# A change to a kernel

A Trainium2 kernel in raw Bass for eight cores. Each change is traced through the code before it is run; then its result is given, and at the end why.

## The inputs

From the reference program:

~~~python
D_MODEL = 2048
BATCH = 4
SEQ = 4096
DEPTH = 1
HEAD_DIM = 64
ATTN_WIDTH = D_MODEL // 2
CONV_WIDTH_CH = D_MODEL - ATTN_WIDTH
N_Q_HEADS = ATTN_WIDTH // HEAD_DIM
N_KV_HEADS = 4
GROUP = N_Q_HEADS // N_KV_HEADS
KV_WIDTH = N_KV_HEADS * HEAD_DIM
N_CONV_GROUPS = CONV_WIDTH_CH // HEAD_DIM
CONV_WIDTH = 3
WINDOW = 128
ROT_DIM = HEAD_DIM // 4
ROPE_THETA = 500000.0
D_FF = ((8 * D_MODEL // 3 + 255) // 256) * 256
IN_WIDTH = ATTN_WIDTH + 2 * KV_WIDTH + 3 * CONV_WIDTH_CH
SPLITS = [ATTN_WIDTH,
          ATTN_WIDTH + KV_WIDTH,
          ATTN_WIDTH + 2 * KV_WIDTH,
          ATTN_WIDTH + 2 * KV_WIDTH + CONV_WIDTH_CH,
          ATTN_WIDTH + 2 * KV_WIDTH + 2 * CONV_WIDTH_CH]
ATTN_SCALE = HEAD_DIM ** -0.5
DEEPNORM_ALPHA = (2 * DEPTH) ** 0.25
DEEPNORM_BETA = (8 * DEPTH) ** -0.25
LN_EPS = 1e-5
RMS_EPS = 1e-6
kernel_name = "hymba_conv_swa_sink_deepnorm_layer"
def setup_inputs(seed: int = 0) -> dict:
    key = jax.random.key(seed)
    ks = jax.random.split(key, 16)
    f32 = jnp.float32
    x = jax.random.normal(ks[0], (BATCH, SEQ, D_MODEL), f32)
    offset = jax.random.randint(ks[1], (BATCH, 1), 0, 1024, dtype=jnp.int32)
    positions = (offset + jnp.arange(SEQ, dtype=jnp.int32)[None, :]).astype(jnp.int32)
    w_in = jax.random.normal(ks[2], (DEPTH, D_MODEL, IN_WIDTH), f32) * D_MODEL ** -0.5
    conv_w = jax.random.normal(ks[3], (DEPTH, CONV_WIDTH, CONV_WIDTH_CH), f32) * CONV_WIDTH ** -0.5
    sinks = jax.random.normal(ks[4], (DEPTH, N_Q_HEADS), f32) * 0.5
    g_attn = 1.0 + 0.02 * jax.random.normal(ks[5], (DEPTH, ATTN_WIDTH), f32)
    g_conv = 1.0 + 0.02 * jax.random.normal(ks[6], (DEPTH, CONV_WIDTH_CH), f32)
    w_out = jax.random.normal(ks[7], (DEPTH, D_MODEL, D_MODEL), f32) * (DEEPNORM_BETA * D_MODEL ** -0.5)
    ln1_g = 1.0 + 0.02 * jax.random.normal(ks[8], (DEPTH, D_MODEL), f32)
    ln1_b = 0.02 * jax.random.normal(ks[9], (DEPTH, D_MODEL), f32)
    w_gate = jax.random.normal(ks[10], (DEPTH, D_MODEL, D_FF), f32) * D_MODEL ** -0.5
    w_up = jax.random.normal(ks[11], (DEPTH, D_MODEL, D_FF), f32) * D_MODEL ** -0.5
    w_down = jax.random.normal(ks[12], (DEPTH, D_FF, D_MODEL), f32) * (DEEPNORM_BETA * D_FF ** -0.5)
    ln2_g = 1.0 + 0.02 * jax.random.normal(ks[13], (DEPTH, D_MODEL), f32)
    ln2_b = 0.02 * jax.random.normal(ks[14], (DEPTH, D_MODEL), f32)
    return {"x": x, "positions": positions, "w_in": w_in, "conv_w": conv_w,
            "sinks": sinks, "g_attn": g_attn, "g_conv": g_conv, "w_out": w_out,
            "ln1_g": ln1_g, "ln1_b": ln1_b, "w_gate": w_gate, "w_up": w_up,
            "w_down": w_down, "ln2_g": ln2_g, "ln2_b": ln2_b}
~~~

## The kernel

This version passes the check below. Parts that the changes do not touch are left out, as marked.

~~~python
import numpy as np
import ml_dtypes
import concourse.bass as bass
import concourse.mybir as mybir
from concourse.bass_utils import run_bass_kernel_spmd
F32 = mybir.dt.float32
BF16 = mybir.dt.bfloat16
I32 = mybir.dt.int32
U8 = mybir.dt.uint8
ALU = mybir.AluOpType
AF = mybir.ActivationFunctionType
AX = mybir.AxisListType
D = 2048
DFF = 5632
NTILE = 17
TOK = NTILE * 128
ALPHA = 2.0 ** 0.25
ATTN_SCALE = 0.125
LN_EPS = 1e-5
RMS_EPS = 1e-6
TWO_PI = 6.283185307179586
C1 = 6.28125
C2 = float(np.float32(TWO_PI - C1))
C3 = float(np.float32(TWO_PI - C1 - C2))
NWS = 3
GRAN = 256
def _dsize(dt):
    return {F32: 4, BF16: 2, I32: 4, U8: 1}[dt]
class Op:
    __slots__ = ("eng", "fn", "r", "w", "dma", "inc", "seq")
    def __init__(self, eng, fn, r, w, dma):
        self.eng, self.fn, self.r, self.w, self.dma = eng, fn, r, w, dma
        self.inc = False
        self.seq = 0
class Prog:
    def __init__(self, nc):
        self.nc = nc
        self.ops = []
        self.E = {"pe": nc.tensor, "act": nc.scalar, "dve": nc.vector, "pool": nc.gpsimd, "sp": nc.sync}
    def add(self, eng, fn, r=(), w=(), dma=None):
        rk, wk = {}, {}
        for x in r:
            for k in (x.res if isinstance(x, View) else (x,)):
                rk[k] = True
                if isinstance(k, tuple) and k[0] == "ps":
                    wk[k] = True
        for x in w:
            for k in (x.res if isinstance(x, View) else (x,)):
                wk[k] = True
        self.ops.append(Op(eng, fn, tuple(rk), tuple(wk), dma))
    def emit(self, final_wait_eng="sp"):
# ... lines 52 to 100 left out
        def sem_of(op):
            key = ("dma", op.dma) if op.dma is not None else op.eng
            if key not in sems:
                sems[key] = nc.alloc_semaphore(f"s{len(sems)}")
            return sems[key]
# ... lines 106 to 126 left out
        for key, v in cnt.items():
            if isinstance(key, tuple) and key[0] == "dma":
                fe.wait_ge(sems[key], v)
        self.stats = dict(n_ops=n, n_wait=nwait, n_sems=len(sems))
class View:
    __slots__ = ("ap", "res")
    def __init__(self, ap, res):
        self.ap, self.res = ap, res
def build():
    nc = bass.Bass("TRN2", target_bir_lowering=False)
    pr = Prog(nc)
    def din(name, shape, dt):
        return nc.dram_tensor(name, list(shape), dt, kind="ExternalInput")
# ... lines 140 to 142 left out
    w_qkv = din("w_qkv", [3, 128, 8192], F32)
    w_cbu = din("w_cbu", [8, 128, 6144], F32)
    w_out = din("w_out", [4, 128, 8192], F32)
# ... lines 146 to 148 left out
    gattn_d = din("gattn", [1, 1024], F32)
    ln1g_d = din("ln1g", [1, D], F32)
    ln1b_d = din("ln1b", [1, D], F32)
# ... lines 152 to 155 left out
    out_c = nc.dram_tensor("out_c", [2048, D], F32, kind="ExternalOutput")
    h1_d = nc.dram_tensor("h1_scr", [2048, D], F32, kind="Internal")
    h1T_d = nc.dram_tensor("h1T_scr", [4, 128, 8192], BF16, kind="Internal")
    total = int(nc.sbuf_bytes_remaining) - 64
    slab = nc.alloc_sbuf_tensor("slab", [128, total], U8)
    base = int(nc.lookup_mloc(slab).addr)
    addr = {}
    class Region:
        def __init__(self, lo, hi):
            self.o, self.hi = lo, hi
        def sb(self, name, free, dt):
            al = GRAN if free * _dsize(dt) >= 1024 else 32
            self.o = (self.o + al - 1) // al * al
            h = nc.alloc_sbuf_tensor_at(name, [128, free], dt, offset=base + self.o)
            addr[id(h)] = (self.o, _dsize(dt))
            self.o += free * _dsize(dt)
            assert self.o <= self.hi, (name, self.o, self.hi)
            return h
    R = Region(0, total)
    ident = R.sb("ident", 128, BF16)
    small = R.sb("small", 224, F32)
    wsl = [R.sb(f"w{i}", 8192, BF16) for i in range(NWS)]
    body = R.o
    A = Region(body, total)
    KT = A.sb("KT", 2 * TOK, BF16)
    Vt = A.sb("Vt", NTILE * 260, BF16)
    xT = A.sb("xT", 4 * 2048, BF16)
    a_first = A.o
    qtok = [A.sb(f"qtok{i}", 1024, BF16) for i in range(4)]
    ktok = [A.sb(f"ktok{i}", 256, BF16) for i in range(4)]
    ropeA = [A.sb(f"ropeA{i}", 128, F32) for i in range(2)]
    ropeB = [A.sb(f"ropeB{i}", 128, F32) for i in range(2)]
    qT = A.sb("qT", 8 * 512, BF16)
    mT = A.sb("mT", 16 * 512, BF16)
    gattn = A.sb("gattn", 1024, F32)
    ones = A.sb("ones", 128, BF16)
    masks = A.sb("masks", 512, BF16)
    cf = A.sb("cf", 64, F32)
    expsink = A.sb("expsink", 16, F32)
    cosT = A.sb("cosT", NTILE * 8, F32)
    snT = A.sb("snT", NTILE * 16, F32)
    zh = A.sb("zh", 16, F32)
    xhz = A.sb("xhz", 32, BF16)
    xpA = A.sb("xpA", 2048, F32)
    junk = A.sb("junk", 512, BF16)
    lngb = A.sb("lngb", 2 * 2048, F32)
    xpQ = Region(addr[id(qtok[0])][0], total).sb("xpQ", 2048, F32)
    assert addr[id(qtok[3])][0] == addr[id(qtok[0])][0] + 3 * 2048
    xpT = Region(addr[id(qT)][0], total).sb("xpT", 2048, F32)
    s_lo = A.o
    rows = [A.sb(f"rows{i}", 2048, F32) for i in range(4)]
    h1b = [A.sb(f"h1b{i}", 2048, BF16) for i in range(2)]
    h1Ts = A.sb("h1Ts", 16 * 512, BF16)
    s_hi = A.o
    S = Region(s_lo, s_hi)
    usb = [S.sb(f"usb{i}", 512, F32) for i in range(2)]
    zc = [S.sb(f"zc{i}", 514, F32) for i in range(2)]
    ybuf = [S.sb(f"y{i}", 512, F32) for i in range(2)]
    sq = [S.sb(f"sq{i}", 512, BF16) for i in range(2)]
    obuf = S.sb("obuf", 8 * 512, F32)
    rstd_c = S.sb("rstd_c", 512, F32)
    pT = [S.sb(f"pT{i}", 1024, BF16) for i in range(4)]
    atok = [S.sb(f"atok{i}", 1024, F32) for i in range(2)]
    mtok = [S.sb(f"mtok{i}", 1024, BF16) for i in range(2)]
    xTh = Region(s_hi - 4096 - 32, s_hi).sb("xTh", 2048, BF16)
    P0 = Region(s_lo, s_hi)
    posi = P0.sb("posi", NTILE, I32)
    posf = P0.sb("posf", NTILE, F32)
    NA = NTILE * 8
    alo, ang, kf, rr, rc, mm_ = [P0.sb(n, NA, F32) for n in ("alo", "ang", "kf", "rr", "rc", "mm_")]
    ki = P0.sb("ki", NA, I32)
    F = Region(body, total)
    h1T = F.sb("h1T", 2 * 8192, BF16)
    assert F.o <= a_first, (F.o, a_first)
    sg = F.sb("sg", 512, F32)
    actT = F.sb("actT", 22 * 1024, BF16)
    lngb2 = F.sb("lngb2", 2 * 2048, F32)
    rows2 = [F.sb(f"rowsf{i}", 2048, F32) for i in range(8)]
    ps = nc.alloc_psum_tensor("ps", [128, 8 * 512], F32)
    psb = ps.bitcast(BF16)
    psid = {id(ps): 4, id(psb): 2}
    cache = {}
    def V(t, off, dims, p0=0, npart=128):
        dims = [list(x) for x in dims]
        key = (id(t), off, tuple(map(tuple, dims)))
        res = cache.get(key)
        if res is None:
            starts = [off]
            for st, c in dims[:-1]:
                starts = [s + st * i for s in starts for i in range(c)]
            st, c = dims[-1]
            lo_, hi_ = min(0, st * (c - 1)), max(0, st * (c - 1))
            out = {}
            if id(t) in psid:
                z = psid[id(t)]
                for s in starts:
                    for b in range((s + lo_) * z // 2048, (s + hi_) * z // 2048 + 1):
                        out[("ps", b)] = True
            else:
                a0, z = addr[id(t)]
                for s in starts:
                    for g in range((a0 + (s + lo_) * z) // GRAN, (a0 + (s + hi_ + 1) * z - 1) // GRAN + 1):
                        out[g] = True
            res = cache[key] = tuple(out)
        Fr = t.shape[1]
        return View(bass.AP(t, p0 * Fr + off, [[Fr, npart]] + dims), res)
    def DAP(t, off, dims):
        return bass.AP(t, off, [list(x) for x in dims])
    def PS(b, off=0, n=512):
        return V(ps, b * 512 + off, [[1, n]])
    def sm(o, n=1):
        return V(small, o, [[1, n]])
    def mm(out, lhsT, rhs, start, stop):
        pr.add("pe", lambda e: e.matmul(out.ap, lhsT=lhsT.ap, rhs=rhs.ap, start=start, stop=stop), r=[lhsT, rhs], w=[out])
    def transpose(out, in_):
        idv = V(ident, 0, [[1, 128]])
        pr.add("pe", lambda e: e.transpose(out=out.ap, in_=in_.ap, identity=idv.ap), r=[in_, idv], w=[out])
    def act(out, in_, func, scale=1.0, bias=None, accum=None):
        kw = {}
        r, w = [in_], [out]
        if isinstance(scale, View):
            r.append(scale)
            kw["scale"] = scale.ap
        elif scale != 1.0:
            kw["scale"] = scale
        if bias is not None:
            r.append(bias)
            kw["bias"] = bias.ap
        if accum is not None:
            w.append(accum)
            kw["accum_out"] = accum.ap
        pr.add("act", lambda e: e.activation(out=out.ap, in_=in_.ap, func=func, **kw), r=r, w=w)
    def acopy(out, in_):
        pr.add("act", lambda e: e.copy(out=out.ap, in_=in_.ap), r=[in_], w=[out])
    def tt(out, in0, in1, op):
        pr.add("dve", lambda e: e.tensor_tensor(out=out.ap, in0=in0.ap, in1=in1.ap, op=op), r=[in0, in1], w=[out])
    def ts(out, in0, s1, s2, op0, op1=None):
        r = [in0] + [s for s in (s1, s2) if isinstance(s, View)]
        g = lambda s: s.ap if isinstance(s, View) else s
        if op1 is None:
            pr.add("dve", lambda e: e.tensor_scalar(out=out.ap, in0=in0.ap, scalar1=g(s1), scalar2=None, op0=op0), r=r, w=[out])
        else:
            pr.add("dve", lambda e: e.tensor_scalar(out=out.ap, in0=in0.ap, scalar1=g(s1), scalar2=g(s2), op0=op0, op1=op1), r=r, w=[out])
    def stt(out, in0, s, in1, op0, op1, accum=None):
        r = [in0, in1] + ([s] if isinstance(s, View) else [])
        w = [out] + ([accum] if accum is not None else [])
        sv = s.ap if isinstance(s, View) else s
        kw = {"accum_out": accum.ap} if accum is not None else {}
        pr.add("dve", lambda e: e.scalar_tensor_tensor(out=out.ap, in0=in0.ap, scalar=sv, in1=in1.ap, op0=op0, op1=op1, **kw), r=r, w=w)
    def dcopy(out, in_):
        pr.add("dve", lambda e: e.tensor_copy(out=out.ap, in_=in_.ap), r=[in_], w=[out])
    def memset(out, val):
        pr.add("dve", lambda e: e.memset(out.ap, val), w=[out])
    def load(eng, out, src, key, r=()):
        pr.add(eng, lambda e: e.dma_start(out=out.ap, in_=src), r=r, w=[out], dma=key)
    def store(dst, in_, key, w=()):
        pr.add("sp", lambda e: e.dma_start(out=dst, in_=in_.ap), r=[in_], w=w, dma=key)
    sm_next = [0]
    def smalloc(n=1):
        o = sm_next[0]
        sm_next[0] += n
        assert sm_next[0] <= 224
        return o
    ws_i = [0]
    def next_ws():
        s = ws_i[0] % NWS
        ws_i[0] += 1
        return s
    def wload(src, n):
        s = next_ws()
        load("pool", V(wsl[s], 0, [[1, n]]), src, ("w", s, 0))
        return s
    def wload2(src):
        s = next_ws()
        for h in range(2):
            load("pool", V(wsl[s], h * 4096, [[1, 4096]]), src[:, h * 4096:(h + 1) * 4096], ("w", s, h))
        return s
    def xload(tile):
        if tile == 0:
            load("pool", V(xTh, 0, [[1, 2048]]), xT_c[0, :, :], ("xTh",))
        else:
            i = (tile - 1) % 4
            load("pool", V(xT, i * 2048, [[1, 2048]]), xT_c[tile, :, :], ("xT", i))
    full = lambda t, n: V(t, 0, [[1, n]])
    load("sp", full(posi, NTILE), pos_c.ap(), ("c", "posi"))
    load("sp", full(cf, 64), cf_d.ap(), ("c", "cf"))
    load("sp", full(ident, 128), ident_d.ap(), ("c", "ident"))
    load("sp", full(masks, 512), mask_d.ap(), ("c", "masks"))
    s_kv = next_ws()
    xload(0)
    for i_ in range(4):
        load("pool", V(wsl[s_kv], i_ * 2048, [[1, 2048]]), w_qkv[2, :, i_ * 2048:(i_ + 1) * 2048], ("wkv", i_))
    for t_ in range(1, 5):
        xload(t_)
    memset(full(ones, 128), 1.0)
    memset(V(Vt, 64, [[65, NTILE * 4]]), 1.0)
    EPS_RMS, EPS_LN = sm(smalloc()), sm(smalloc())
    memset(EPS_RMS, RMS_EPS)
    memset(EPS_LN, LN_EPS)
    a1 = lambda t: full(t, NA)
    dcopy(full(posf, NTILE), full(posi, NTILE))
    bcp = V(posf, 0, [[1, NTILE], [0, 8]])
    tt(V(ang, 0, [[8, NTILE], [1, 8]]), bcp, V(cf, 0, [[0, NTILE], [1, 8]]), ALU.mult)
    tt(V(alo, 0, [[8, NTILE], [1, 8]]), bcp, V(cf, 8, [[0, NTILE], [1, 8]]), ALU.mult)
    ts(a1(kf), a1(ang), 1.0 / TWO_PI, None, ALU.mult)
    dcopy(a1(ki), a1(kf))
    dcopy(a1(kf), a1(ki))
    stt(a1(rr), a1(kf), -C1, a1(ang), ALU.mult, ALU.add)
    stt(a1(rr), a1(kf), -C2, a1(rr), ALU.mult, ALU.add)
    stt(a1(rr), a1(kf), -C3, a1(rr), ALU.mult, ALU.add)
    tt(a1(rr), a1(rr), a1(alo), ALU.add)
    def wrap(t):
        ts(a1(mm_), a1(t), float(np.pi), -TWO_PI, ALU.is_gt, ALU.mult)
        tt(a1(t), a1(t), a1(mm_), ALU.add)
        ts(a1(mm_), a1(t), -float(np.pi), TWO_PI, ALU.is_lt, ALU.mult)
        tt(a1(t), a1(t), a1(mm_), ALU.add)
        ts(a1(t), a1(t), 3.1415925, -3.1415925, ALU.min, ALU.max)
# ... lines 373 to 379 left out
    act(full(expsink, 16), V(cf, 48, [[1, 16]]), AF.Exp)
    def ln_stats(o):
        def s1():
            pr.add("dve", lambda e: e.tensor_reduce(out=V(small, o + 8, [[1, 2]]).ap, in_=V(small, o, [[4, 2], [1, 4]]).ap, op=ALU.add, axis=AX.X), r=[sm(o, 8)], w=[sm(o + 8, 2)])
            ts(sm(o + 10), sm(o + 8), -1.0 / D, None, ALU.mult)
            tt(sm(o + 11), sm(o + 10), sm(o + 10), ALU.mult)
            stt(sm(o + 11), sm(o + 9), 1.0 / D, sm(o + 11), ALU.mult, ALU.subtract)
            act(sm(o + 12), sm(o + 11), AF.Ln, bias=EPS_LN)
            act(sm(o + 13), sm(o + 12), AF.Exp, scale=-0.5)
        return s1
    def ln_apply(row, o, gb, half=None):
        lo, n = (0, 2048) if half is None else (half * 1024, 1024)
        def s2():
            rv = V(row, lo, [[1, n]])
            stt(rv, rv, sm(o + 10), V(gb, lo, [[1, n]]), ALU.add, ALU.mult)
            stt(rv, rv, sm(o + 13), V(gb, 2048 + lo, [[1, n]]), ALU.mult, ALU.add)
        return s2
    ln1_o = [smalloc(14) for _ in range(4)]
    att_o = smalloc(2 * 8 + 4 * 3)
    def ln1_tail(p, t, banks):
        hb = h1b[t % 2]
        def cast():
            store(h1_d[(4 * p + t) * 128:(4 * p + t + 1) * 128, :], full(rows[t], 2048), ("h1", t), w=[("dh1", 4 * p + t)])
            acopy(full(hb, 2048), full(rows[t], 2048))
        def tr():
            b0, b1 = (nb8(), nb8()) if p == 3 else banks
            for c in range(16):
                b = b0 if c < 8 else b1
                transpose(V(psb, b * 1024 + (c % 8) * 128, [[1, 128]]), V(hb, c * 128, [[1, 128]]))
            acopy(V(h1Ts, t * 128, [[512, 8], [1, 128]]), V(psb, b0 * 1024, [[128, 8], [1, 128]]))
            dcopy(V(h1Ts, 8 * 512 + t * 128, [[512, 8], [1, 128]]), V(psb, b1 * 1024, [[128, 8], [1, 128]]))
            if t == 3:
                store(h1T_d[p, :, :], full(h1Ts, 8192), ("h1Ts",), w=[("dh1T", p)])
        return cast, tr
    bank = [0]
    def nb8():
        b = bank[0] % 8
        bank[0] += 1
        return b
    def h1T_load(b_):
        for th in range(2):
            load("sp", V(h1T, th * 8192, [[1, 8192]]), h1T_d[2 * b_ + th, :, :], ("h1T", th), r=[("dh1T", 2 * b_ + th)])
    bg = {}
    def run_bg(point):
        for f in bg.pop(point, ()):
            f()
    wq = {}
    wq[2] = s_kv
    for p in range(4):
        tiles = ([0] if p == 0 else []) + [1 + 4 * p + i for i in range(4)]
        rot = [4, 5, 6, 7]
        ri = [0]
        def nb():
            b = rot[ri[0] % 4]
            ri[0] += 1
            return b
        def xcol(tile, c):
            if tile == 0:
                return V(xTh, c * 128, [[1, 128]])
            return V(xT, ((tile - 1) % 4) * 2048 + c * 128, [[1, 128]])
        def rope(b, tile, nh, dst, dst_dims, i):
            if nh == 8:
                hd = [[64, 8]]
                bc = lambda t_, o_, inner: V(t_, o_, [[0, 8]] + inner)
                tmp = lambda t_: V(t_, 0, [[16, 8], [1, 16]])
                tmp3 = lambda t_: V(t_, 0, [[16, 8], [8, 2], [1, 8]])
            else:
                hd = [[64, 4]]
                bc = lambda t_, o_, inner: V(t_, o_, [[0, 4]] + inner)
                tmp = lambda t_: V(t_, 0, [[16, 4], [1, 16]])
                tmp3 = lambda t_: V(t_, 0, [[16, 4], [8, 2], [1, 8]])
            tt(tmp3(ropeA[i]), V(ps, b * 512, hd + [[8, 2], [1, 8]]), bc(cosT, tile * 8, [[0, 2], [1, 8]]), ALU.mult)
            tt(tmp3(ropeB[i]), V(ps, b * 512 + 8, hd + [[-8, 2], [1, 8]]), bc(snT, tile * 16, [[8, 2], [1, 8]]), ALU.mult)
            tt(V(dst[0], dst[1], dst_dims), tmp(ropeA[i]) if nh == 8 else V(ropeA[i], 0, [[32, 2], [16, 2], [1, 16]]),
               tmp(ropeB[i]) if nh == 8 else V(ropeB[i], 0, [[32, 2], [16, 2], [1, 16]]), ALU.add)
        def qkv_group(cg, tile):
            s = wq[cg]
            b = nb()
            for c in range(16):
                mm(PS(b), xcol(tile, c), V(wsl[s], c * 512, [[1, 512]]), c == 0, c == 15)
            i = (tile + cg) % 2
            tl = (tile - 1) % 4
            if cg < 2:
                q = qtok[tl]
                acopy(V(q, cg * 64 + 16, [[128, 8], [1, 48]]), V(ps, b * 512 + 16, [[64, 8], [1, 48]]))
                rope(b, tile, 8, (q, cg * 64), [[128, 8], [1, 16]], i)
            else:
                kt = ktok[tl]
                acopy(V(kt, 16, [[64, 2], [128, 2], [1, 48]]), V(ps, b * 512 + 16, [[128, 2], [64, 2], [1, 48]]))
                acopy(V(Vt, tile * 260, [[65, 4], [1, 64]]), V(ps, b * 512 + 256, [[64, 4], [1, 64]]))
                rope(b, tile, 4, (kt, 0), [[64, 2], [128, 2], [1, 16]], i)
        def k_tr(tile):
            tl = (tile - 1) % 4
            b = nb()
            for c in range(2):
                transpose(V(psb, b * 1024 + c * 128, [[1, 128]]), V(ktok[tl], c * 128, [[1, 128]]))
            dcopy(V(KT, tile * 128, [[TOK, 2], [1, 128]]), V(psb, b * 1024, [[128, 2], [1, 128]]))
        def q_tr(tile):
            tl = (tile - 1) % 4
            b = nb()
            for j in range(8):
                transpose(V(psb, b * 1024 + j * 128, [[1, 128]]), V(qtok[tl], j * 128, [[1, 128]]))
            acopy(V(qT, tl * 128, [[512, 8], [1, 128]]), V(psb, b * 1024, [[128, 8], [1, 128]]))
        def att_scores(a):
            t, c = a // 2, a % 2
            gp = 4 * p + t
            mko = 256 if (p == 0 and t == 0) else 0
            for ci, tile in ((0, gp), (1, gp + 1)):
                for kk in range(2):
                    mm(PS(2 * kk + ci), V(KT, c * TOK + tile * 128, [[1, 128]], p0=64 * kk, npart=64),
                       V(qT, 4 * c * 512 + t * 128, [[512, 4], [1, 128]], p0=64 * kk, npart=64), True, True)
            for kk in range(2):
                buf = pT[(2 * a + kk) % 4]
                act(full(buf, 1024), V(ps, 2 * kk * 512, [[1, 1024]]), AF.Exp, scale=ATTN_SCALE)
                pr_v = V(buf, 0, [[512, 2], [128, 4], [1, 128]])
                tt(pr_v, pr_v, V(masks, mko, [[128, 2], [0, 4], [1, 128]]), ALU.mult)
        def att_pv(a):
            t, c = a // 2, a % 2
            gp = 4 * p + t
            for kk in range(2):
                kv = c + 2 * kk
                buf = pT[(2 * a + kk) % 4]
                for g in range(4):
                    for ci, tile in ((0, gp), (1, gp + 1)):
                        mm(PS(2 * kk, g * 65, 65), V(buf, ci * 512 + g * 128, [[1, 128]]), V(Vt, tile * 260 + kv * 65, [[1, 65]]), ci == 0, ci == 1)
            at = atok[t % 2]
            so = att_o + 16 + (t % 4) * 3
            for kk in range(2):
                kv = c + 2 * kk
                do = att_o + 8 * kk
                tt(sm(do, 4), V(ps, 2 * kk * 512 + 64, [[65, 4]]), V(expsink, 4 * kv, [[1, 4]]), ALU.add)
                pr.add("dve", lambda e, do=do: e.reciprocal(out=sm(do + 4, 4).ap, in_=sm(do, 4).ap), r=[sm(do, 4)], w=[sm(do + 4, 4)])
                tt(V(at, kv * 256, [[64, 4], [1, 64]]), V(ps, 2 * kk * 512, [[65, 4], [1, 64]]), V(small, do + 4, [[1, 4], [0, 64]]), ALU.mult)
            sqv = V(at, c * 256, [[512, 2], [1, 256]])
            act(V(junk, 0, [[256, 2], [1, 256]]), sqv, AF.Square, accum=sm(so + c))
        def att_norm(t):
            so = att_o + 16 + (t % 4) * 3
            tt(sm(so + 2), sm(so), sm(so + 1), ALU.add)
            act(sm(so + 2), sm(so + 2), AF.Ln, scale=1.0 / 1024.0, bias=EPS_RMS)
            act(sm(so + 2), sm(so + 2), AF.Exp, scale=-0.5)
            stt(full(mtok[t % 2], 1024), full(atok[t % 2], 1024), sm(so + 2), full(gattn, 1024), ALU.mult, ALU.mult)
        def att_mt(t):
            for j in range(8):
                transpose(V(psb, 3 * 1024 + j * 128, [[1, 128]]), V(mtok[t % 2], j * 128, [[1, 128]]))
            acopy(V(mT, t * 128, [[512, 8], [1, 128]]), V(psb, 3 * 1024, [[128, 8], [1, 128]]))
        def conv_mm(s, g, b):
            for c in range(16):
                mm(PS(b), V(wsl[s], c * 384 + g * 128, [[1, 128]]), V(xT, c * 128, [[2048, 4], [1, 128]]), c == 0, c == 15)
        def conv_halo(s):
            for g, off in ((0, 0), (2, 2)):
                for c in range(16):
                    mm(PS(1, off, 2), V(wsl[s], c * 384 + g * 128, [[1, 128]]), V(xhz, c * 2, [[1, 2]]), c == 0, c == 15)
        qn = [0]
        def q_step(cg, tile):
            qkv_group(cg, tile)
            run_bg(qn[0])
            qn[0] += 1
        if p == 0:
            dcopy(V(xhz, 0, [[2, 16], [1, 2]]), V(xTh, 126, [[128, 16], [1, 2]]))
            wq[0] = wload2(w_qkv[0, :, :])
            wq[1] = wload2(w_qkv[1, :, :])
        own = tiles[-4:]
        for i, tile in enumerate(tiles):
            q_step(2, tile)
            if i >= 2:
                k_tr(tiles[i - 2])
        cbu = {}
        cbu[0] = wload(w_cbu[0, :, :], 6144)
        q_step(0, own[0])
        k_tr(own[2])
        q_step(0, own[1])
        k_tr(own[3])
        for tile in own[2:]:
            q_step(0, tile)
        cbu[1] = wload(w_cbu[1, :, :], 6144)
        q_step(1, own[0])
        q_step(1, own[1])
        q_tr(own[0])
        q_step(1, own[2])
        att_scores(0)
        q_tr(own[1])
        q_step(1, own[3])
        cbu[2] = wload(w_cbu[2, :, :], 6144)
        att_pv(0)
        q_tr(own[2])
        if p == 0:
            load("sp", full(gattn, 1024), DAP(gattn_d, 0, [[0, 128], [1, 1024]]), ("c", "gattn"))
            load("sp", V(lngb, 0, [[1, 2048]]), DAP(ln1g_d, 0, [[0, 128], [1, D]]), ("lng", 0))
            load("sp", V(lngb, 2048, [[1, 2048]]), DAP(ln1b_d, 0, [[0, 128], [1, D]]), ("lng", 1))
        def xpl(dt):
            dst, key = ((xpA, 0), (xpQ, 1), (xpT, 2), (xpA, 0))[dt]
            r0 = (1 + 4 * p) * 128
            load("sp", V(dst, 0, [[512, 4], [1, 512]]), DAP(x_c, r0 * D + dt * 512, [[D, 128], [128 * D, 4], [1, 512]]), ("xp", key))
        xpl(0)
        wo = {}
        BS = 7
        for u in range(8):
            s = cbu[u]
            zs = u % 2
            a = u + 1
            if a < 8:
                att_scores(a)
            conv_mm(s, 0, 4)
            if u == 0:
                q_tr_late = own[3]
                b_save = rot
                tl = (q_tr_late - 1) % 4
                for j in range(8):
                    transpose(V(psb, 7 * 1024 + j * 128, [[1, 128]]), V(qtok[tl], j * 128, [[1, 128]]))
                acopy(V(qT, tl * 128, [[512, 8], [1, 128]]), V(psb, 7 * 1024, [[128, 8], [1, 128]]))
            conv_mm(s, 2, 5)
            if p == 0:
                conv_halo(s)
            acopy(full(usb[zs], 512), PS(5))
            if p == 0:
                o_uh = att_o
                uh = V(rstd_c, 2 * u, [[1, 2]])
                acopy(uh, PS(1, 2, 2))
                tt(V(zc[zs], 0, [[1, 2]]), PS(1, 0, 2), uh, ALU.mult)
            else:
                dcopy(V(zc[zs], 0, [[1, 2]]), V(zh, 2 * u, [[1, 2]]))
            if u == 1:
                xpl(1)
            elif u == 7:
                xpl(2)
            if a < 8:
                att_pv(a)
            if u in (1, 3, 5, 7):
                att_mt(u // 2)
            if u >= 1:
                mm(PS(BS), full(ones, 128), full(sq[(u - 1) % 2], 512), u == 1, False)
            tt(V(zc[zs], 2, [[1, 512]]), PS(4), full(usb[zs], 512), ALU.mult)
            act(full(ybuf[zs], 512), V(zc[zs], 2, [[1, 512]]), AF.Copy, scale=V(cf, 16 + 3 * u + 2, [[1, 1]]))
            dcopy(V(zh, 2 * u, [[1, 2]]), V(zc[zs], 512, [[1, 2]]))
            stt(full(ybuf[zs], 512), V(zc[zs], 1, [[1, 512]]), V(cf, 16 + 3 * u + 1, [[1, 1]]), full(ybuf[zs], 512), ALU.mult, ALU.add)
            stt(full(ybuf[zs], 512), V(zc[zs], 0, [[1, 512]]), V(cf, 16 + 3 * u, [[1, 1]]), full(ybuf[zs], 512), ALU.mult, ALU.add)
            if a < 8 and a % 2 == 1:
                att_norm(a // 2)
            conv_mm(s, 1, 6)
            if u + 3 < 8:
                cbu[u + 3] = wload(w_cbu[u + 3, :, :], 6144)
            elif u + 3 - 8 < 3:
                d_ = u + 3 - 8
                wo[d_] = wload2(w_out[d_, :, :])
            ob = V(obuf, u * 512, [[1, 512]])
            tt(ob, PS(6), full(ybuf[zs], 512), ALU.mult)
            act(full(sq[zs], 512), ob, AF.Square)
        if p < 3:
            for i in range(4):
                xload(1 + 4 * (p + 1) + i)
        else:
            h1T_load(0)
        def og(dt, t, b, lo):
            for c in range(8 * lo, 8 * lo + 8):
                mm(PS(b), V(mT, c * 512 + t * 128, [[1, 128]]), V(wsl[wo[dt]], c * 512, [[1, 512]]), c == 0, c == 15)
        order = [(dt, t) for dt in range(4) for t in range(4)]
        lead = {}
        for k in range(5):
            lead[k] = k
            og(order[k][0], order[k][1], k, 0)
            if k == 0:
                mm(PS(BS), full(ones, 128), full(sq[1], 512), False, True)
        act(full(rstd_c, 512), PS(BS), AF.Ln, scale=1.0 / 1024.0, bias=EPS_RMS)
        act(full(rstd_c, 512), full(rstd_c, 512), AF.Exp, scale=-0.5)
        for j in range(8):
            stt(V(mT, (8 + j) * 512, [[1, 512]]), V(obuf, j * 512, [[1, 512]]), V(cf, 40 + j, [[1, 1]]), full(rstd_c, 512), ALU.mult, ALU.mult)
        def o_evac(k, b):
            dt, t = order[k]
            o = ln1_o[t]
            rv = V(rows[t], dt * 512, [[1, 512]])
            stt(rv, V((xpA, xpQ, xpT, xpA)[dt], t * 512, [[1, 512]]), ALPHA, PS(b), ALU.mult, ALU.add, accum=sm(o + dt))
            act(full(junk, 512), rv, AF.Square, accum=sm(o + 4 + dt))
        bseq = [5, 6, 7, 0, 1, 2, 3, 4]
        for k, (dt, t) in enumerate(order):
            if k < 5:
                b = k
            else:
                b = bseq[(k - 5) % 8]
                og(dt, t, b, 0)
            og(dt, t, b, 1)
            if k == 3:
                wo[3] = wload2(w_out[3, :, :])
            elif k in (7, 11, 15) and p < 3:
                cg = {7: 2, 11: 0, 15: 1}[k]
                wq[cg] = wload2(w_qkv[cg, :, :])
            o_evac(k, b)
            if k == 3:
                xpl(3)
            if k >= 13:
                ln_stats(ln1_o[k - 13])()
        ln_stats(ln1_o[3])()
        bg = {}
        for t in range(4):
            cast, tr = ln1_tail(p, t, ((0, 1), (2, 3))[t % 2])
            bg.setdefault(2 * t, []).append(ln_apply(rows[t], ln1_o[t], lngb, 0))
            bg.setdefault(2 * t + 1, []).extend([ln_apply(rows[t], ln1_o[t], lngb, 1), cast])
            bg.setdefault(2 * t + 3, []).append(tr)
    ln2_o = [smalloc(14) for _ in range(8)]
    load_seq = []
    for b_ in range(2):
        for hf in range(2):
            load_seq += [("gu", hf * 11 + i) for i in range(11)]
            load_seq += [("dn", hf * 2 + pc, dt) for dt in range(3 if b_ + hf == 2 else 4) for pc in range(2)]
    lpos = [0]
    slot_of = {}
    def ensure(n):
        while lpos[0] < min(n, len(load_seq)):
            k = load_seq[lpos[0]]
            if k[0] == "gu":
                slot_of[lpos[0]] = wload(w_gu[k[1], :, :], 8192)
            else:
                slot_of[lpos[0]] = wload(w_down[k[1], k[2], :, :], 5632)
            lpos[0] += 1
    use = [0]
    def take():
        i = use[0]
        use[0] += 1
        ensure(i + NWS)
        return slot_of[i]
    todo = []
    gn = [0]
    def ln2_full(b_, t):
        def f1():
            ln_stats(ln2_o[t])()
            ln_apply(rows2[t], ln2_o[t], lngb2)()
            r0 = (8 * b_ + t) * 128
            store(out_c[r0:r0 + 128, :], full(rows2[t], 2048), ("out", t))
        return f1
    def rows_load(b_, t):
        r0 = (8 * b_ + t) * 128
        load("sp", full(rows2[t], 2048), h1_d[r0:r0 + 128, :], ("rows2", t), r=[("dh1", 8 * b_ + t)])
    for b_ in range(2):
        for hf in range(2):
            for fp in range(11):
                s = take()
                for i in range(2):
                    f = 2 * fp + i
                    for th in range(2):
                        bg_, bu_ = nb8(), nb8()
                        for gi, bb in ((0, bg_), (1, bu_)):
                            for c in range(16):
                                mm(PS(bb), V(wsl[s], c * 512 + gi * 256 + i * 128, [[1, 128]]), V(h1T, th * 8192 + c * 512, [[1, 512]]), c == 0, c == 15)
                        act(full(sg, 512), PS(bg_), AF.Silu)
                        tt(V(actT, f * 1024 + th * 512, [[1, 512]]), PS(bu_), full(sg, 512), ALU.mult)
                        if b_ == 0 and hf == 0:
                            run_bg(gn[0])
                        gn[0] += 1
                    if b_ == 0 and hf == 0 and f == 4:
                        load("sp", V(lngb2, 0, [[1, 2048]]), DAP(ln2g_d, 0, [[0, 128], [1, D]]), ("lng2", 0))
                        load("sp", V(lngb2, 2048, [[1, 2048]]), DAP(ln2b_d, 0, [[0, 128], [1, D]]), ("lng2", 1))
                        for t in range(8):
                            rows_load(0, t)
                    if b_ == 1 and hf == 0 and f >= 1 and todo:
                        t = todo.pop(0)
                        ln2_full(0, t)()
                        if t >= 2:
                            rows_load(1, t - 2)
                        if t == 7:
                            rows_load(1, 6)
                            rows_load(1, 7)
            if hf == 1 and b_ == 0:
                h1T_load(1)
            final = b_ == 1 and hf == 1
            def dn(b, w, w0, pc, t):
                for k in range(11):
                    mm(PS(b), V(actT, (pc * 11 + k) * 1024 + t * 128, [[1, 128]]), V(w, w0 + k * 512, [[1, 512]]), pc == 0 and k == 0, pc == 1 and k == 10)
            def d_evac(b, dt, t):
                rv = V(rows2[t], dt * 512, [[1, 512]])
                if hf == 0:
                    stt(rv, rv, ALPHA, PS(b), ALU.mult, ALU.add)
                else:
                    stt(rv, rv, 1.0, PS(b), ALU.mult, ALU.add, accum=sm(ln2_o[t] + dt))
                    act(full(sg, 512), rv, AF.Square, accum=sm(ln2_o[t] + 4 + dt))
            for dt in range(2 if final else 4):
                bks = [nb8() for _ in range(8)]
                for pc in range(2):
                    s = take()
                    for t in range(8):
                        dn(bks[t], wsl[s], 0, pc, t)
                        if pc == 1:
                            d_evac(bks[t], dt, t)
                if final and dt == 0:
                    for pc in range(2):
                        load("pool", V(h1T, pc * 8192, [[1, 5632]]), w_down[2 + pc, 3, :, :], ("wl", pc))
            if final:
                s0, s1 = take(), take()
                for t in range(8):
                    for dt, ws_ in ((2, ((wsl[s0], 0), (wsl[s1], 0))), (3, ((h1T, 0), (h1T, 8192)))):
                        b = nb8()
                        for pc in range(2):
                            dn(b, ws_[pc][0], ws_[pc][1], pc, t)
                        d_evac(b, dt, t)
                    ln2_full(1, t)()
            if hf == 1 and b_ == 0:
                todo = list(range(8))
    pr.emit()
    return nc, pr
def _host_consts():
    bf = ml_dtypes.bfloat16
    ident = np.eye(128, dtype=np.float32).astype(bf)
    k = np.arange(128)[:, None]
    q = np.arange(128)[None, :]
    maskp = (k > q).astype(np.float32).astype(bf)
    maskc = (k <= q).astype(np.float32).astype(bf)
    inv64 = 500000.0 ** (-np.arange(0, 16, 2, dtype=np.float64) / 16.0)
    hi = inv64.astype(np.float32)
    lo = (inv64 - hi.astype(np.float64)).astype(np.float32)
    invf = np.broadcast_to(np.concatenate([hi, lo])[None, :], (128, 16)).copy()
    return ident, maskp, maskc, invf
_CACHE = {}
def make_in_maps(x, positions, w_in, conv_w, sinks, g_attn, g_conv, w_out, ln1_g, ln1_b, w_gate, w_up, w_down, ln2_g, ln2_b, cores=range(8)):
    ident, maskp, maskc, invf = _host_consts()
    f = lambda a: np.ascontiguousarray(np.asarray(a, dtype=np.float32))
# ... lines 793 to 795 left out
    qkv = f(wi[:, :1536].reshape(16, 128, 3, 512).transpose(2, 1, 0, 3)).reshape(3, 128, 8192)
    cbu = f(wi[:, 1536:].reshape(16, 128, 3, 8, 128).transpose(3, 1, 0, 2, 4)).reshape(8, 128, 6144)
    wo = f(np.asarray(w_out[0]).reshape(16, 128, 4, 512).transpose(2, 1, 0, 3)).reshape(4, 128, 8192)
# ... lines 799 to 828 left out
def kernel(**inputs):
    if "nc" not in _CACHE:
        _CACHE["nc"] = build()[0]
    nc = _CACHE["nc"]
    maps = make_in_maps(**inputs)
    res = run_bass_kernel_spmd(nc, maps, core_ids=list(range(8)))
    out = np.empty((4, 4096, D), np.float32)
    for core in range(8):
        b, half = core // 2, core % 2
        out[b, half * 2048:(half + 1) * 2048] = np.asarray(res.results[core]["out_c"])
    return out
~~~

## The check

Each version is built for the chip and then run in the instruction-level simulator with its race detector on. The run must end, and the outputs must be finite and agree with the reference within bounds. A version can fail by a data race, a semaphore race, a deadlock, NaN or inf, wrong values, a read of memory that it has not written, or a refusal by the build. The simulator fills memory that was never written with NaN and refuses most reads of bytes that still belong to an earlier tile.

## Change 1, to the kernel above

~~~diff
--- before.py
+++ after.py
@@ -177,48 +177,56 @@
     wsl = [R.sb(f"w{i}", 8192, BF16) for i in range(NWS)]
     body = R.o
     A = Region(body, total)
-    KT = A.sb("KT", 2 * TOK, BF16)
-    Vt = A.sb("Vt", NTILE * 260, BF16)
+    KT = A.sb("KT", 2 * 640, BF16)
+    Vt = A.sb("Vt", 5 * 260, BF16)
     xT = A.sb("xT", 4 * 2048, BF16)
-    a_first = A.o
-    qtok = [A.sb(f"qtok{i}", 1024, BF16) for i in range(4)]
     ktok = [A.sb(f"ktok{i}", 256, BF16) for i in range(4)]
+    rope_lo = (A.o + GRAN - 1) // GRAN * GRAN
+    A.o = rope_lo
     ropeA = [A.sb(f"ropeA{i}", 128, F32) for i in range(2)]
     ropeB = [A.sb(f"ropeB{i}", 128, F32) for i in range(2)]
-    qT = A.sb("qT", 8 * 512, BF16)
-    mT = A.sb("mT", 16 * 512, BF16)
     gattn = A.sb("gattn", 1024, F32)
-    ones = A.sb("ones", 128, BF16)
     masks = A.sb("masks", 512, BF16)
-    cf = A.sb("cf", 64, F32)
-    expsink = A.sb("expsink", 16, F32)
     cosT = A.sb("cosT", NTILE * 8, F32)
     snT = A.sb("snT", NTILE * 16, F32)
     zh = A.sb("zh", 16, F32)
     xhz = A.sb("xhz", 32, BF16)
-    xpA = A.sb("xpA", 2048, F32)
+    expsink = A.sb("expsink", 16, F32)
+    A.o = max(A.o, body + 4 * 8192)
+    wsl.append(A.sb("w3", 8192, BF16))
+    qtok = [A.sb(f"qtok{i}", 1024, BF16) for i in range(4)]
+    qT = A.sb("qT", 8 * 512, BF16)
+    mT = A.sb("mT", 16 * 512, BF16)
+    ones = A.sb("ones", 128, BF16)
+    cf = A.sb("cf", 64, F32)
     junk = A.sb("junk", 512, BF16)
     lngb = A.sb("lngb", 2 * 2048, F32)
-    xpQ = Region(addr[id(qtok[0])][0], total).sb("xpQ", 2048, F32)
+    xpA = A.sb("xpA", 2048, F32)
+    at_ = lambda t: Region(addr[id(t)][0], total)
+    xpQ = at_(qtok[0]).sb("xpQ", 2048, F32)
     assert addr[id(qtok[3])][0] == addr[id(qtok[0])][0] + 3 * 2048
-    xpT = Region(addr[id(qT)][0], total).sb("xpT", 2048, F32)
+    xpT = at_(qT).sb("xpT", 2048, F32)
+    h1Ts = at_(mT).sb("h1Ts", 16 * 512, BF16)
     s_lo = A.o
     rows = [A.sb(f"rows{i}", 2048, F32) for i in range(4)]
+    b_lo = A.o
     h1b = [A.sb(f"h1b{i}", 2048, BF16) for i in range(2)]
-    h1Ts = A.sb("h1Ts", 16 * 512, BF16)
-    s_hi = A.o
-    S = Region(s_lo, s_hi)
+    xpB = at_(h1b[0]).sb("xpB", 2048, F32)
+    S = Region(s_lo, b_lo)
+    atok = [S.sb(f"atok{i}", 1024, F32) for i in range(2)]
+    pT = [S.sb(f"pT{i}", 1024, BF16) for i in range(4)]
+    mtok = [S.sb(f"mtok{i}", 1024, BF16) for i in range(2)]
+    zc = [S.sb(f"zc{i}", 514, F32) for i in range(2)]
+    sq = [S.sb(f"sq{i}", 512, BF16) for i in range(2)]
+    rstd_c = S.sb("rstd_c", 512, F32)
+    obuf = [S.sb("ob0", 512, F32), Region(rope_lo, rope_lo + 2048).sb("ob1", 512, F32)]
+    S = Region(b_lo, total)
     usb = [S.sb(f"usb{i}", 512, F32) for i in range(2)]
-    zc = [S.sb(f"zc{i}", 514, F32) for i in range(2)]
     ybuf = [S.sb(f"y{i}", 512, F32) for i in range(2)]
-    sq = [S.sb(f"sq{i}", 512, BF16) for i in range(2)]
-    obuf = S.sb("obuf", 8 * 512, F32)
-    rstd_c = S.sb("rstd_c", 512, F32)
-    pT = [S.sb(f"pT{i}", 1024, BF16) for i in range(4)]
-    atok = [S.sb(f"atok{i}", 1024, F32) for i in range(2)]
-    mtok = [S.sb(f"mtok{i}", 1024, BF16) for i in range(2)]
-    xTh = Region(s_hi - 4096 - 32, s_hi).sb("xTh", 2048, BF16)
-    P0 = Region(s_lo, s_hi)
+    obuf += [S.sb(f"ob{i}", 512, F32) for i in range(2, 8)]
+    s_hi = S.o
+    xTh = Region(s_hi - 4096, s_hi).sb("xTh", 2048, BF16)
+    P0 = Region(s_lo, b_lo)
     posi = P0.sb("posi", NTILE, I32)
     posf = P0.sb("posf", NTILE, F32)
     NA = NTILE * 8
@@ -226,7 +234,7 @@
     ki = P0.sb("ki", NA, I32)
     F = Region(body, total)
     h1T = F.sb("h1T", 2 * 8192, BF16)
-    assert F.o <= a_first, (F.o, a_first)
+    assert F.o <= addr[id(wsl[3])][0]
     sg = F.sb("sg", 512, F32)
     actT = F.sb("actT", 22 * 1024, BF16)
     lngb2 = F.sb("lngb2", 2 * 2048, F32)
@@ -316,19 +324,30 @@
         sm_next[0] += n
         assert sm_next[0] <= 224
         return o
+    ab_seq = [(w_, i) for p in range(4) for w_, n in (("qkv", 3), ("cbu", 8), ("out", 4)) for i in ((2, 0, 1) if w_ == "qkv" else range(n))]
+    ab_n = [0, 0]
+    def ab_load():
+        i = ab_n[0]
+        ab_n[0] += 1
+        if i >= len(ab_seq):
+            return
+        w_, k = ab_seq[i]
+        src = {"qkv": w_qkv, "cbu": w_cbu, "out": w_out}[w_][k, :, :]
+        n = 6144 if w_ == "cbu" else 8192
+        s = i % 4
+        parts = 4 if i == 0 else (1 if w_ == "cbu" else 2)
+        for h in range(parts):
+            m = n // parts
+            load("pool", V(wsl[s], h * m, [[1, m]]), src[:, h * m:(h + 1) * m], ("w", s, h))
+    def ab_take():
+        i = ab_n[1]
+        ab_n[1] += 1
+        return i % 4
     ws_i = [0]
-    def next_ws():
+    def wload(src, n):
         s = ws_i[0] % NWS
         ws_i[0] += 1
-        return s
-    def wload(src, n):
-        s = next_ws()
         load("pool", V(wsl[s], 0, [[1, n]]), src, ("w", s, 0))
-        return s
-    def wload2(src):
-        s = next_ws()
-        for h in range(2):
-            load("pool", V(wsl[s], h * 4096, [[1, 4096]]), src[:, h * 4096:(h + 1) * 4096], ("w", s, h))
         return s
     def xload(tile):
         if tile == 0:
@@ -341,14 +360,14 @@
     load("sp", full(cf, 64), cf_d.ap(), ("c", "cf"))
     load("sp", full(ident, 128), ident_d.ap(), ("c", "ident"))
     load("sp", full(masks, 512), mask_d.ap(), ("c", "masks"))
-    s_kv = next_ws()
     xload(0)
-    for i_ in range(4):
-        load("pool", V(wsl[s_kv], i_ * 2048, [[1, 2048]]), w_qkv[2, :, i_ * 2048:(i_ + 1) * 2048], ("wkv", i_))
+    ab_load()
     for t_ in range(1, 5):
         xload(t_)
+    for _ in range(3):
+        ab_load()
     memset(full(ones, 128), 1.0)
-    memset(V(Vt, 64, [[65, NTILE * 4]]), 1.0)
+    memset(V(Vt, 64, [[65, 20]]), 1.0)
     EPS_RMS, EPS_LN = sm(smalloc()), sm(smalloc())
     memset(EPS_RMS, RMS_EPS)
     memset(EPS_LN, LN_EPS)
@@ -424,7 +443,6 @@
         for f in bg.pop(point, ()):
             f()
     wq = {}
-    wq[2] = s_kv
     for p in range(4):
         tiles = ([0] if p == 0 else []) + [1 + 4 * p + i for i in range(4)]
         rot = [4, 5, 6, 7]
@@ -466,14 +484,14 @@
             else:
                 kt = ktok[tl]
                 acopy(V(kt, 16, [[64, 2], [128, 2], [1, 48]]), V(ps, b * 512 + 16, [[128, 2], [64, 2], [1, 48]]))
-                acopy(V(Vt, tile * 260, [[65, 4], [1, 64]]), V(ps, b * 512 + 256, [[64, 4], [1, 64]]))
+                acopy(V(Vt, tile % 5 * 260, [[65, 4], [1, 64]]), V(ps, b * 512 + 256, [[64, 4], [1, 64]]))
                 rope(b, tile, 4, (kt, 0), [[64, 2], [128, 2], [1, 16]], i)
         def k_tr(tile):
             tl = (tile - 1) % 4
             b = nb()
             for c in range(2):
                 transpose(V(psb, b * 1024 + c * 128, [[1, 128]]), V(ktok[tl], c * 128, [[1, 128]]))
-            dcopy(V(KT, tile * 128, [[TOK, 2], [1, 128]]), V(psb, b * 1024, [[128, 2], [1, 128]]))
+            dcopy(V(KT, tile % 5 * 128, [[640, 2], [1, 128]]), V(psb, b * 1024, [[128, 2], [1, 128]]))
         def q_tr(tile):
             tl = (tile - 1) % 4
             b = nb()
@@ -486,7 +504,7 @@
             mko = 256 if (p == 0 and t == 0) else 0
             for ci, tile in ((0, gp), (1, gp + 1)):
                 for kk in range(2):
-                    mm(PS(2 * kk + ci), V(KT, c * TOK + tile * 128, [[1, 128]], p0=64 * kk, npart=64),
+                    mm(PS(2 * kk + ci), V(KT, c * 640 + tile % 5 * 128, [[1, 128]], p0=64 * kk, npart=64),
                        V(qT, 4 * c * 512 + t * 128, [[512, 4], [1, 128]], p0=64 * kk, npart=64), True, True)
             for kk in range(2):
                 buf = pT[(2 * a + kk) % 4]
@@ -501,7 +519,7 @@
                 buf = pT[(2 * a + kk) % 4]
                 for g in range(4):
                     for ci, tile in ((0, gp), (1, gp + 1)):
-                        mm(PS(2 * kk, g * 65, 65), V(buf, ci * 512 + g * 128, [[1, 128]]), V(Vt, tile * 260 + kv * 65, [[1, 65]]), ci == 0, ci == 1)
+                        mm(PS(2 * kk, g * 65, 65), V(buf, ci * 512 + g * 128, [[1, 128]]), V(Vt, tile % 5 * 260 + kv * 65, [[1, 65]]), ci == 0, ci == 1)
             at = atok[t % 2]
             so = att_o + 16 + (t % 4) * 3
             for kk in range(2):
@@ -536,22 +554,22 @@
             qn[0] += 1
         if p == 0:
             dcopy(V(xhz, 0, [[2, 16], [1, 2]]), V(xTh, 126, [[128, 16], [1, 2]]))
-            wq[0] = wload2(w_qkv[0, :, :])
-            wq[1] = wload2(w_qkv[1, :, :])
         own = tiles[-4:]
+        wq[2] = ab_take()
         for i, tile in enumerate(tiles):
             q_step(2, tile)
             if i >= 2:
                 k_tr(tiles[i - 2])
-        cbu = {}
-        cbu[0] = wload(w_cbu[0, :, :], 6144)
+        ab_load()
+        wq[0] = ab_take()
         q_step(0, own[0])
         k_tr(own[2])
         q_step(0, own[1])
         k_tr(own[3])
         for tile in own[2:]:
             q_step(0, tile)
-        cbu[1] = wload(w_cbu[1, :, :], 6144)
+        ab_load()
+        wq[1] = ab_take()
         q_step(1, own[0])
         q_step(1, own[1])
         q_tr(own[0])
@@ -559,28 +577,28 @@
         att_scores(0)
         q_tr(own[1])
         q_step(1, own[3])
-        cbu[2] = wload(w_cbu[2, :, :], 6144)
+        ab_load()
         att_pv(0)
         q_tr(own[2])
         if p == 0:
-            load("sp", full(gattn, 1024), DAP(gattn_d, 0, [[0, 128], [1, 1024]]), ("c", "gattn"))
-            load("sp", V(lngb, 0, [[1, 2048]]), DAP(ln1g_d, 0, [[0, 128], [1, D]]), ("lng", 0))
-            load("sp", V(lngb, 2048, [[1, 2048]]), DAP(ln1b_d, 0, [[0, 128], [1, D]]), ("lng", 1))
+            behind = [V(wsl[wq[1]], 4096, [[1, 4096]])]
+            load("sp", full(gattn, 1024), DAP(gattn_d, 0, [[0, 128], [1, 1024]]), ("c", "gattn"), r=behind)
         def xpl(dt):
-            dst, key = ((xpA, 0), (xpQ, 1), (xpT, 2), (xpA, 0))[dt]
+            dst, key = ((xpA, 0), (xpQ, 1), (xpT, 2), (xpB, 3))[dt]
             r0 = (1 + 4 * p) * 128
             load("sp", V(dst, 0, [[512, 4], [1, 512]]), DAP(x_c, r0 * D + dt * 512, [[D, 128], [128 * D, 4], [1, 512]]), ("xp", key))
-        xpl(0)
-        wo = {}
+        if p > 0:
+            xpl(0)
         BS = 7
         for u in range(8):
-            s = cbu[u]
+            s = ab_take()
             zs = u % 2
             a = u + 1
-            if a < 8:
+            if 0 < u < 7:
                 att_scores(a)
             conv_mm(s, 0, 4)
             if u == 0:
+                att_scores(a)
                 q_tr_late = own[3]
                 b_save = rot
                 tl = (q_tr_late - 1) % 4
@@ -600,6 +618,10 @@
                 dcopy(V(zc[zs], 0, [[1, 2]]), V(zh, 2 * u, [[1, 2]]))
             if u == 1:
                 xpl(1)
+            elif u == 3 and p == 0:
+                load("sp", V(lngb, 0, [[1, 2048]]), DAP(ln1g_d, 0, [[0, 128], [1, D]]), ("lng", 0))
+                load("sp", V(lngb, 2048, [[1, 2048]]), DAP(ln1b_d, 0, [[0, 128], [1, D]]), ("lng", 1))
+                xpl(0)
             elif u == 7:
                 xpl(2)
             if a < 8:
@@ -616,19 +638,15 @@
             if a < 8 and a % 2 == 1:
                 att_norm(a // 2)
             conv_mm(s, 1, 6)
-            if u + 3 < 8:
-                cbu[u + 3] = wload(w_cbu[u + 3, :, :], 6144)
-            elif u + 3 - 8 < 3:
-                d_ = u + 3 - 8
-                wo[d_] = wload2(w_out[d_, :, :])
-            ob = V(obuf, u * 512, [[1, 512]])
+            ab_load()
+            ob = full(obuf[u], 512)
             tt(ob, PS(6), full(ybuf[zs], 512), ALU.mult)
             act(full(sq[zs], 512), ob, AF.Square)
         if p < 3:
             for i in range(4):
                 xload(1 + 4 * (p + 1) + i)
-        else:
-            h1T_load(0)
+        xpl(3)
+        wo = [ab_take() for _ in range(4)]
         def og(dt, t, b, lo):
             for c in range(8 * lo, 8 * lo + 8):
                 mm(PS(b), V(mT, c * 512 + t * 128, [[1, 128]]), V(wsl[wo[dt]], c * 512, [[1, 512]]), c == 0, c == 15)
@@ -642,12 +660,14 @@
         act(full(rstd_c, 512), PS(BS), AF.Ln, scale=1.0 / 1024.0, bias=EPS_RMS)
         act(full(rstd_c, 512), full(rstd_c, 512), AF.Exp, scale=-0.5)
         for j in range(8):
-            stt(V(mT, (8 + j) * 512, [[1, 512]]), V(obuf, j * 512, [[1, 512]]), V(cf, 40 + j, [[1, 1]]), full(rstd_c, 512), ALU.mult, ALU.mult)
+            stt(V(mT, (8 + j) * 512, [[1, 512]]), full(obuf[j], 512), V(cf, 40 + j, [[1, 1]]), full(rstd_c, 512), ALU.mult, ALU.mult)
+        if p == 3:
+            h1T_load(0)
         def o_evac(k, b):
             dt, t = order[k]
             o = ln1_o[t]
             rv = V(rows[t], dt * 512, [[1, 512]])
-            stt(rv, V((xpA, xpQ, xpT, xpA)[dt], t * 512, [[1, 512]]), ALPHA, PS(b), ALU.mult, ALU.add, accum=sm(o + dt))
+            stt(rv, V((xpA, xpQ, xpT, xpB)[dt], t * 512, [[1, 512]]), ALPHA, PS(b), ALU.mult, ALU.add, accum=sm(o + dt))
             act(full(junk, 512), rv, AF.Square, accum=sm(o + 4 + dt))
         bseq = [5, 6, 7, 0, 1, 2, 3, 4]
         for k, (dt, t) in enumerate(order):
@@ -657,14 +677,9 @@
                 b = bseq[(k - 5) % 8]
                 og(dt, t, b, 0)
             og(dt, t, b, 1)
-            if k == 3:
-                wo[3] = wload2(w_out[3, :, :])
-            elif k in (7, 11, 15) and p < 3:
-                cg = {7: 2, 11: 0, 15: 1}[k]
-                wq[cg] = wload2(w_qkv[cg, :, :])
+            if t == 3:
+                ab_load()
             o_evac(k, b)
-            if k == 3:
-                xpl(3)
             if k >= 13:
                 ln_stats(ln1_o[k - 13])()
         ln_stats(ln1_o[3])()
@@ -673,7 +688,7 @@
             cast, tr = ln1_tail(p, t, ((0, 1), (2, 3))[t % 2])
             bg.setdefault(2 * t, []).append(ln_apply(rows[t], ln1_o[t], lngb, 0))
             bg.setdefault(2 * t + 1, []).extend([ln_apply(rows[t], ln1_o[t], lngb, 1), cast])
-            bg.setdefault(2 * t + 3, []).append(tr)
+            bg.setdefault(2 * t + 4, []).append(tr)
     ln2_o = [smalloc(14) for _ in range(8)]
     load_seq = []
     for b_ in range(2):
@@ -698,6 +713,9 @@
         return slot_of[i]
     todo = []
     gn = [0]
+    def ln2_half(t, h):
+        ln_apply(rows2[t], ln2_o[t], lngb2, h)()
+        store(out_c[(8 + t) * 128:(9 + t) * 128, h * 1024:(h + 1) * 1024], V(rows2[t], h * 1024, [[1, 1024]]), ("outh", t, h))
     def ln2_full(b_, t):
         def f1():
             ln_stats(ln2_o[t])()
@@ -724,7 +742,7 @@
                         if b_ == 0 and hf == 0:
                             run_bg(gn[0])
                         gn[0] += 1
-                    if b_ == 0 and hf == 0 and f == 4:
+                    if b_ == 0 and hf == 0 and f == 6:
                         load("sp", V(lngb2, 0, [[1, 2048]]), DAP(ln2g_d, 0, [[0, 128], [1, D]]), ("lng2", 0))
                         load("sp", V(lngb2, 2048, [[1, 2048]]), DAP(ln2b_d, 0, [[0, 128], [1, D]]), ("lng2", 1))
                         for t in range(8):
@@ -769,7 +787,13 @@
                         for pc in range(2):
                             dn(b, ws_[pc][0], ws_[pc][1], pc, t)
                         d_evac(b, dt, t)
-                    ln2_full(1, t)()
+                        if dt == 2 and t > 0:
+                            ln_stats(ln2_o[t - 1])()
+                            ln2_half(t - 1, 0)
+                            ln2_half(t - 1, 1)
+                ln_stats(ln2_o[7])()
+                ln2_half(7, 0)
+                ln2_half(7, 1)
             if hf == 1 and b_ == 0:
                 todo = list(range(8))
     pr.emit()
~~~

### Trace

1. Hunks, in order.
 - Layout: `KT` and `Vt` shrink to five tiles. A fourth weight slot `w3` is added. `h1Ts` aliases `mT`, and `xpB` aliases `h1b`. The S buffers are split over `rows` and the space after `b_lo`. `obuf` becomes eight tensors, with `ob1` over the rope scratch.
 - Assert on `F.o` against `w3`.
 - `ab_load`/`ab_take` replace `next_ws`/`wload2`; `wload` keeps its own counter.
 - Prologue: four loads; the `Vt` memset takes 20 columns.
 - `tile % 5` in the K/V writes and reads.
 - Pass body: `ab_*` calls, the `behind` read, moved `xpl`, `lngb` and `att_scores(1)`.
 - `h1T_load(0)` moves after the `mT` scaling; dt 3 reads `xpB`.
 - `tr` moves to point `2*t+4`, the lngb2/rows2 loads to f == 6.
 - Final tail: `ln2_half` with 16 DMA keys.

2. Space, in bytes from `body` (50432, a multiple of 256). KT 0-2560, Vt to 5160, xT 5376-21760, ktok to 23808 (= `rope_lo`, 93*256), rope to 25856, gattn to 29952, masks to 30976, cosT to 31520, snT 31744-32832, zh, xhz and expsink to 33024. So `w3` is 33024-49408, qtok to 57600, qT to 65792, mT to 82176, ones and cf to 82688, junk to 83712, lngb to 100096, xpA to 108288 = `s_lo`. rows end at 141056 = `b_lo`, h1b at 149248. usb and ybuf fill 141056-149248; ob2-ob7 end at 161536. The S part inside rows ends at 31232 of 32768. F is unchanged and ends at 161792, above 161536, so the unchanged F extent sets the need. `F.o` = 32768 after h1T is below 33024, so the assert holds.

3. Do the aliases escape dependency tracking? `V` derives granules from addresses (`addr[id(h)] = (self.o, ...)`), so aliased tensors yield the same keys. The body of `emit` is left out; its inputs are right. What remains is whether program order overwrites a live value.

4. K/V ring. Pass 0 writes tiles 0-4 in slots 0-4. Pass 1 writes tiles 5-8 in slots 0-3 and needs tile 4, in slot 4. Pass 3 writes 13-16 in slots 3,4,0,1 and needs tile 12, in slot 2. The slot left unwritten is always the halo. The memset's last index is 64+65*19 = 1299 of 1300, and V copies write only 64 of each 65 columns, so the ones survive.

5. Weight ring. Can a load land before the last read of its slot? Loads 0-3 come in the prologue. Load 4 (slot 0) follows all `q_step(2, ...)`, load 5 follows the cg 0 steps, load 6 follows `q_step(1, own[3])`. In trip u, `s = ab_take()` is item 3+u, and after `conv_mm(s, 1, 6)` load 7+u goes to the same slot: u=0 item 3 then 7, u=4 item 7 then 11, u=7 item 10 then 14. `wo` is items 11-14. At t == 3 of each dt, after `og(dt, t, b, 1)`, load 15+dt reuses that slot; the early lead of k=4 reads only wo[1], which is released at k=7. Pass 1 takes item 15, qkv[2], as `ab_seq` orders. At item 60 `ab_load` returns. Each take follows its load.

6. Do the DMA semaphores of a slot mix loads? The keys are `("w", s, h)`. A reload of a key overlaps the earlier region, whose matmul reads waited for the earlier load. Keys h=2,3 are used once. The Trainium skill warns of two DMAs in flight on one semaphore; here the reload's write dependency keeps them apart. `behind` names slot 2 after load 6 was added: the gattn DMA waits for load 6 and the older qkv half, both earlier in order. It delays, without a cycle. The printed dependencies all point backwards.

7. `h1Ts` over `mT`. In pass p+1, `tr` writes at points 4, 6, 8, 10 and the store follows at 10; passes 1-3 have 12 points (0-11). The previous pass's `mT` reads are over, and the first new `mT` write is `att_mt(0)` at u=1. Closed.

8. `h1b`: cast t at 2t+1, `tr` t at 2t+4, cast t+2 at 2t+5, so each buffer is read before reuse. usb (same bytes) is first written at u=0, after point 11. `xpl(3)` comes after trip 7's last ybuf read, and `o_evac` reads xpB from k=12; the next cast comes later. Closed.

9. `rows` under atok, pT, mtok, zc, sq, rstd_c and ob0. The old rows are last read at point 7; pT is first written after point 10. At the end of the pass, the first rows write is `o_evac(0)`, after `mm(PS(BS)...sq[1])` and after the loop that reads obuf and rstd_c. atok is last read in `att_norm(3)` at u=6, mtok in `att_mt(3)` at u=7. ob1 is written at u=1, after the last rope of the pass, and read before the next pass. xTh lies under ob6 and ob7, first written at u=6 of pass 0; its last reads are tile 0's matmuls and the xhz copy. The position scratch lies inside atok[0], written by `att_pv(0)`, after the prologue (lines 373 to 379 are left out).

10. Moved scores. `att_scores(1)` now follows `conv_mm(s, 0, 4)`, needs only qT tile 0, and precedes `conv_halo` on bank 1 and `att_pv(1)`. Trips u=1..6 give a=2..7, so all eight run. xpT is loaded at u=7, after `att_scores(7)` in trip 6; xpQ at u=1, after qtok[3]'s transpose in trip 0. xpA at u=3 of pass 0, and lngb, are loaded before first use.

11. `h1T_load(0)` overwrites 0-32768, ob1 included. It follows the loop reading `obuf[j]`, and attention, rope and convolution of pass 3 are over. It reads dh1T 0 and 1, stored in passes 1 and 2. zh beyond 32832 is outside.

12. FFN overlap with the last tail. sg 32768-34816 crosses w3, whose last read is dt 3. actT reaches 65792 at f=15, whose first point is 30; h1Ts is finished at point 10. lngb2 (79872-96256) and rows2 cover the end of h1Ts, lngb, rows and h1b: their loads follow f=6, when points 0-13 have run. At the old f=4 only points 0-9 would have run; the moved constant fits the moved `tr`.

13. FFN weights: `wload` starts at slot 0 of three; every out item was read before, and take i issues load i+2, in the slot that item i-1 has left. The `("wl", pc)` loads are untouched.

14. Final tail. At (t, dt=2) `ln2_half(t-1, ...)` follows dt 3 of t-1, so all eight sums exist. Halves 0 and 1 cover 2048 columns; rows (8+t)*128 reach 2048 at t=7, done after the loop. The keys come to about 69 DMA semaphores plus the engines, below the 256 on the core, of which some are reserved. Operands keep their earlier shapes, engines and memories.

15. Weighing: no fault was found. The riskiest access is the h1Ts alias of mT with the delayed `tr`; `bg.setdefault(2 * t + 4, [])` ending at point 10, before `att_mt` and before the f == 6 loads, closes it. Residual doubt rests in the unprinted `emit`. The forecast is a pass.

Verdict before the run: it passes the check (chance of passing: 88 in 100).

### Result

The version passed the check. It also gave the right result on a Trainium2 chip.

## Why change 1 passed

A near version read memory that it had not written, or went out of bounds:

~~~text
RuntimeError: Attempt to read data for sbuf tensor ob1_102 (id: 66) accessed memory that's potentially conflicting with
  - h1T_123 (line 169, 
~~~

From that version to this one:

~~~diff
--- before.py
+++ after.py
@@ -646,6 +646,4 @@
             for i in range(4):
                 xload(1 + 4 * (p + 1) + i)
-        else:
-            h1T_load(0)
         xpl(3)
         wo = [ab_take() for _ in range(4)]
@@ -664,4 +662,6 @@
         for j in range(8):
             stt(V(mT, (8 + j) * 512, [[1, 512]]), full(obuf[j], 512), V(cf, 40 + j, [[1, 1]]), full(rstd_c, 512), ALU.mult, ALU.mult)
+        if p == 3:
+            h1T_load(0)
         def o_evac(k, b):
             dt, t = order[k]
@@ -743,5 +743,5 @@
                             run_bg(gn[0])
                         gn[0] += 1
-                    if b_ == 0 and hf == 0 and f == 4:
+                    if b_ == 0 and hf == 0 and f == 6:
                         load("sp", V(lngb2, 0, [[1, 2048]]), DAP(ln2g_d, 0, [[0, 128], [1, D]]), ("lng2", 0))
                         load("sp", V(lngb2, 2048, [[1, 2048]]), DAP(ln2b_d, 0, [[0, 128], [1, D]]), ("lng2", 1))
~~~

The easiest place to break was `ob1`, which `Region(rope_lo, rope_lo + 2048).sb("ob1", 512, F32)` puts at bytes 23808 to 25856 from `body`. `h1T` covers bytes 0 to 32768. In pass 3 the load of `h1T` must therefore come after the loop that reads `full(obuf[j], 512)` into `mT`, and `if p == 3: h1T_load(0)` stands just below that loop.

In the near version the load stood in `else: h1T_load(0)`, above the loop. Dependencies follow program order, so the tracking would order the reads after the overwrite instead of refusing it. The message names `ob1` read against `h1T`, which is exactly that pair. The rule is from the code: an alias keeps its value only until the next write in program order.

The move to `f == 6` guards a second overlap. Tile 3's `tr` is at point 10. After `f == 4` only points 0 to 9 have run, so the loads of `lngb2` and `rows2` would precede a `tr` that still writes `h1Ts` and reads `h1b[1]` in their bytes. This second fault was not run, as the near version stopped earlier.

The trace in hindsight. The forecast was right. Step 11 decided it: the `h1T` load "follows the loop reading `obuf[j]`". Step 12 closed the second overlap with correct points.

Step 6 is false in "A reload of a key overlaps the earlier region": key `("w", 0, 1)` covers elements 2048 to 4095 in item 0, and 4096 to 8191 in item 12. Order holds through items 4 and 8, whose writes wait for matmuls that read all of the earlier load.

Step 15 ranks `h1Ts` over `mT` as riskiest; the run points to `ob1` under `h1T`. Steps 3, 9 and 15 leaned on left-out lines; the pass settles those doubts for this version. The byte totals and the count of 69 DMA semaphores recount correctly.

Step 14 is too wide in "Operands keep their earlier shapes": `ln2_half` stores 1024 columns where `ln2_full` stored 2048 for these tiles, and the `Vt` memset takes 20 columns where it took 68. Neither bears on the result.

To carry over. When a buffer is moved onto bytes that a later phase's prefetch overwrites, check in program order that its last read precedes that load; dependency tracking by address orders the accesses but does not restore the lost value. When deferred work moves to a later point, recount whether loads over its buffers still follow it.
